# A change to a kernel

A Trainium2 kernel in raw Bass. Each change is traced through the code before it is run; then its result is given, and at the end why.

## The inputs

From the reference program:

~~~python
D_MODEL = 1024
BATCH = 1
SEQ = 256
DEPTH = 2
ROPE_THETA = 500000.0
EPS = 1e-6
NEG = -1e30
Q_BLOCK = 128
GROUP_WIDTH = D_MODEL // 4
D_MIX = 4 * GROUP_WIDTH
MLA_HEADS = 4
MLA_NOPE = 64
MLA_ROPE = 32
MLA_QK = MLA_NOPE + MLA_ROPE
MLA_V = GROUP_WIDTH // MLA_HEADS
MLA_Q_RANK = 256
MLA_KV_RANK = 128
CONV_WIDTH = 3
SG_CHUNK = 128
SG_GROUPS = 4
SG_GDIM = GROUP_WIDTH // SG_GROUPS
MOBA_HEADS = 4
MOBA_HD = GROUP_WIDTH // MOBA_HEADS
MOBA_ROT = MOBA_HD // 4
MOBA_BLOCK = 256
MOBA_TOPK = 3
SPLIT_SIZES = (
    MLA_Q_RANK, MLA_KV_RANK, MLA_ROPE, GROUP_WIDTH,
    GROUP_WIDTH, GROUP_WIDTH, GROUP_WIDTH, GROUP_WIDTH,
    GROUP_WIDTH, GROUP_WIDTH, GROUP_WIDTH,
    GROUP_WIDTH, GROUP_WIDTH, GROUP_WIDTH, GROUP_WIDTH,
)
D_IN = 3488
GRID_W = 64
N_HEADS = 16
HEAD_DIM = D_MODEL // N_HEADS
NA_ROWS = 8
NA_COLS = 16
NA_QCOLS = NA_COLS
NA_KCOLS = 2 * NA_COLS
GQA_KV_HEADS = 4
GQA_GROUP = N_HEADS // GQA_KV_HEADS
ROPE_THETA_2 = 10000.0
N_GROUPS = 4
TOP_K = 2
def setup_inputs(seed=0):
    out = dict(first_inputs(seed))
    for name, value in second_inputs(seed + 1).items():
        if name != "x":
            out[name + "_2"] = value
    return out
def setup_inputs(seed=0):
    import zlib
    import numpy as np
    out = dict(_drawn_inputs(seed))
    spreads = {}
    factors = {'mla_q_norm_g': 5.778,
     'mla_kv_norm_g': 4.991,
     'mla_q_g': 7.83,
     'mla_k_nope_g': 6.844,
     'mla_k_rope_g': 8.0,
     'sg_ln_g': 3.03,
     'sg_ln_b': 4.871,
     'moba_q_g': 7.915,
     'moba_k_g': 8.0,
     'ada_b_2': 4.471,
     'na_rpb_2': 7.134,
     'gqa_q_norm_2': 31.033,
     'gqa_k_norm_2': 29.135,
     'moe_b_group_2': 4.688,
     'moe_b_expert_2': 8.0}
    for name, (base, spread) in spreads.items():
        noise = np.random.default_rng([zlib.crc32(name.encode()), seed]).standard_normal(out[name].shape)
        drawn = base * np.exp(spread * noise) if base else spread * noise
        out[name] = __import__('jax').numpy.asarray(drawn.astype(out[name].dtype))
    for name, factor in factors.items():
        out[name] = (out[name] * factor).astype(out[name].dtype)
    return out
~~~

## The kernel

This version passes the check below. Parts that the changes do not touch are left out, as marked.

~~~python
import itertools
from contextlib import ExitStack
import numpy as np
import concourse.bass as bass
from concourse import mybir
F32 = mybir.dt.float32
I32 = mybir.dt.int32
ALU = mybir.AluOpType
ACT = mybir.ActivationFunctionType
AX = mybir.AxisListType.X
P = 128
NT = 2
D = 1024
# ... lines 14 to 31 left out
RING = 5
# ... lines 33 to 35 left out
NE = 32
NQ = NE // 4
# ... lines 38 to 62 left out
A_BIG, A_XN, A_HT, A_YT, A_WA, A_SS, A_EE, A_ET, A_ROWS, A_UQ, A_UKV, A_SGW, A_END = (
    0, 6976, 9024, 11072, 13120, 15168, 17216, 19264, 21312, 22912, 23680, 24192, 24896)
A_O, A_AG = 12288, 16384
class Engine:
    def __init__(self, e, sem):
        self.e, self.sem, self.n, self.past, self.last = e, sem, 0, {}, None
    def wait_ge(self, sem, value):
        if self.past.get(sem.name, 0) < value:
            self.past[sem.name] = value
            self.e.wait_ge(sem, value)
    def step(self, ins):
        ins.then_inc(self.sem, 1)
        self.n += 1
        self.last = (self.sem, self.n)
        return self.last
    def tell(self, ins, sem, value):
        ins.then_inc(sem, 1)
        self.last = (sem, value)
        return self.last
    def chain(self):
        if self.last:
            self.wait_ge(*self.last)
# ... lines 85 to 91 left out
def program(nc, A, out):
    with ExitStack() as ctx:
# ... lines 94 to 96 left out
        def sem(name):
            if name not in sems:
                sems[name] = ctx.enter_context(nc.semaphore("s_" + name))
            return sems[name]
        ring = sb("ring", [P, RING, 4096])
        AR = sb("AR", [P, A_END])
        X = sb("X", [P, NT, D])
# ... lines 104 to 126 left out
        ones = sb("ones", [P, 128])
# ... lines 128 to 164 left out
        ident = cst[:, K_ID:K_ID + 128]
# ... lines 166 to 196 left out
        GKT = BF[:, 5120:6144].rearrange("p (b n) -> p b n", b=4)
# ... lines 198 to 202 left out
        bn_s = st[:, 0:24].rearrange("p (t c n) -> p t c n", t=NT, c=2)
        bn_a = st[:, 24:28].rearrange("p (t n) -> p t n", t=NT)
        ACC = X
        XH = view(A_EE, NT, D)
        XG = [view(A_ET + 1024 * u, NC, 128) for u in range(2)]
        YS = view(A_ROWS, D)
        SEL = [[view(A_ROWS + 1024 + 256 * u + 128 * t, 4, CAP) for t in range(NT)] for u in range(2)]
        GS = [view(A_ROWS + 1536 + 256 * u, NT, 128) for u in range(2)]
        GST = [view(A_ROWS + 2048 + 256 * u, 256) for u in range(2)]
        AT = [view(A_ROWS + 2560 + 512 * u, 4, 128) for u in range(2)]
        AA = [view(A_AG + 128 * u, 128) for u in range(2)]
        SG = [view(A_AG + 256 + 128 * u, 128) for u in range(2)]
        LN_IN = YS, view(A_ET + 1024, D)
        LN_OUT = view(A_ET, D), view(A_ET + 1024, D)
        G2 = [mpart[:, 512 * j:512 * j + 512] for j in range(2)]
# ... lines 218 to 229 left out
        def filled(*name):
            b, n = RESULT[name]
            return sem(f"filled{b}"), n
        def drained(*name):
            b, n = RESULT[name]
            return sem(f"drained{b}"), n
        def bank(*name):
            return banks[RESULT[name][0]]
# ... lines 238 to 286 left out
                return sem("end"), 16 * (name[1] + 1)
# ... lines 288 to 291 left out
        def rows_of_four(i, f):
            return piece(("dn", i, NQ - 1, "row", f), 4, 1024)
        def ends_of_four(i, n):
            return slots[PIECE["dn", i, NQ - 1, "end", n][0]][:, 2048 * n:2048 * n + 2048].rearrange("p (c n) -> p c n", c=4)
# ... lines 296 to 341 left out
        def _(eng):
            pe = Engine(eng, sem("pe"))
            def begin(b, *name):
                if n_results[b]:
                    pe.wait_ge(sem(f"drained{b}"), n_results[b])
                n_results[b] += 1
                RESULT[name] = b, n_results[b]
                return banks[b]
            def end(ins, *name):
                ins.then_inc(filled(*name)[0], 1)
# ... lines 352 to 375 left out
            def total(m, b):
                o = begin(b, "adaT", m)
                pe.wait_ge(sem("ones"), 1)
# ... lines 379 to 383 left out
            def gate_rows(n, to, *name):
                o = [begin(to[h], *name, h) for h in range(2)]
                pe.wait_ge(sem("ones"), 1)
# ... lines 387 to 390 left out
            def router_sums(i, b):
                o = begin(b, "lsum", i)
                pe.wait_ge(sem("ones"), 1)
                pe.wait_ge(sem("lpart"), i + 1)
                end(product(o[:, 0:72], [(ones[:, :], LPART)]), "lsum", i)
            def first_layer(l):
# ... lines 397 to 416 left out
                def spatial():
                    o = begin(next_bank(), "spat", l)
                    pe.wait_ge(sem("ones"), 1)
# ... lines 420 to 432 left out
                def deviations():
                    o = begin(2, "rsb", l)
                    pe.wait_ge(sem("ones"), 1)
# ... lines 436 to 588 left out
            def common(i, f):
# ... lines 590 to 599 left out
                c0 = 256 * (q % 2)
# ... lines 601 to 613 left out
            def neighbourhood():
                def unit(f):
                    o = begin(next_bank(), "na", f)[:, 0:256]
                    kind, a = f[0], [int(x) for x in f[1:]]
                    if kind in "kq":
# ... lines 619 to 621 left out
                        c0 = 128 * (a[0] % 4)
                        ins = product(o[:, :], [(w[:, c, c0:c0 + 128], HT[:, c, :]) for c in range(NC)])
                    elif kind == "p":
# ... lines 625 to 628 left out
                        for x in range(2):
                            c0 = 128 * (b % 4 + x)
                            ins = product(o[:, 128 * x:128 * x + 128],
                                          [(w[:, c, c0:c0 + 128], HT[:, c, 128 * t:128 * t + 128]) for c in range(NC)])
                    else:
# ... lines 634 to 637 left out
                        c0 = 256 * (r % 2)
                        ins = product(o[:, :], [(HT[:, c, 128 * t:128 * t + 128], w[:, c, c0:c0 + 256]) for c in range(NC)])
# ... lines 640 to 642 left out
                columns(X, "mT", 0)
# ... lines 644 to 648 left out
                def fill():
                    for f in todo.pop(0):
                        if f[0] == "t":
                            total(int(f[1:]), next_bank())
                        elif f == "l":
                            router_sums(0, next_bank())
                        elif f[0] in "go":
# ... lines 656 to 667 left out
            def grouped():
                def unit(f):
                    o = begin(next_bank(), "gqa", f)
# ... lines 671 to 679 left out
                    elif kind == "K":
# ... lines 681 to 697 left out
                def fill():
                    if len(todo) == 3:
                        fill_bank[0] = [7, 0, 1]
                    for f in todo.pop(0):
                        if f == "l":
                            router_sums(1, next_bank())
                        elif f[0] in "go":
# ... lines 705 to 714 left out
            def logits(i, t):
                o = begin(2 + t, "rt", i, t)
# ... lines 717 to 719 left out
            def busy(n, b):
                pe.wait_ge(sem(f"drained{b}"), n_results[b])
                for _ in range(n):
                    eng.matmul(banks[b][:, :], ident, cst[:, K_TRI:K_TRI + 512], start=True, stop=True)
            def router(i):
# ... lines 725 to 727 left out
                up = cst[:, K_UP:K_UP + 128]
                o = begin(4, "pos", i)
                pe.wait_ge(sem("asg"), i + 1)
                eng.matmul(o[:, 0:32], up, R_ASG[:, 0, :], start=True, stop=True)
# ... lines 732 to 743 stand in the diff
                        o = begin(b, "xg", i, q, b)
                        pe.wait_ge(sem("xn"), 4 * i + 2)
                        pe.wait_ge(sem("sel"), 8 * i + q + 1)
                        for cc in range(4):
# ... lines 748 to 752 left out
                for q in range(NQ):
                    u = q % 2
                    def hidden(j):
                        o = begin(4, "aT", i, q, j)
                        pe.wait_ge(*drained("gu", i, q, j))
                        end(turn(o[:, 0:128], AA[j % 2]), "aT", i, q, j)
                    for j in range(4):
                        o = begin(2 + j % 2, "gu", i, q, j)
# ... lines 761 to 773 left out
                            if not m:
                                DONE[name] = pe.step(ins)
                        end(ins, "gu", i, q, j)
# ... lines 777 to 785 stand in the diff
                        ins = turn(o[:, 128 * t:128 * t + 128], GS[u][:, t, :])
                    end(ins, "gsT", i, q)
                    if i and not q:
                        gate_rows(3, (7, 1), "g2", 1)
# ... lines 790 to 798 stand in the diff
                            pe.wait_ge(*drained("aT", i, q, j))
                        for f in range(4):
                            for j in range(4):
                                name = "dn", i, q, j
                                w = piece(name, 4, 1024)[:, f, 512 * n:512 * n + 512]
                                pe.wait_ge(*loaded(*name))
                                ins = eng.matmul(o[32 * j:32 * j + 32, :], AT[u][:, j, 32 * f:32 * f + 32], w,
                                                 start=f == 0, stop=f == 3)
                                DONE[name] = filled("dn", i, q, n)
                        end(ins, "dn", i, q, n)
                    def down_rows():
                        o = [begin(5 + n, "dn", i, q, n) for n in range(2)]
                        for j in range(4):
                            pe.wait_ge(*drained("aT", i, q, j))
                        for f in range(3):
                            pe.wait_ge(*loaded("dn", i, q, "row", f))
                            for n in range(2):
                                for j in range(4):
                                    ins = eng.matmul(o[n][32 * j:32 * j + 32, :], AT[u][:, j, 32 * f:32 * f + 32],
# ... lines 818 to 830 stand in the diff
                            pe.wait_ge(*drained("dn", i, q, n))
                            pe.wait_ge(*drained("gsT", i, q))
# ... lines 833 to 847 stand in the diff
                for b in range(8):
                    eng.wait_ge(sem(f"drained{b}"), n_results[b])
                eng.wait_ge(sem("xn"), 4 * i + 2)
# ... lines 851 to 900 left out
        def _(eng):
            v = Engine(eng, sem("v"))
            def tt(o, a, b, op):
                return eng.tensor_tensor(o, a, b, op)
# ... lines 905 to 908 left out
            def stt(o, a, s, b, op0, op1):
                return eng.scalar_tensor_tensor(out=o, in0=a, scalar=s, in1=b, op0=op0, op1=op1)
            def red(o, a, op):
                return eng.tensor_reduce(o, a, AX, op)
            def free(ins, *name):
                return v.tell(ins, *drained(*name))
            def rope_tables():
# ... lines 916 to 922 left out
                def reduce_angle(dst, shift):
# ... lines 924 to 928 left out
                    v.step(ts(rk, rk, MAGIC, ALU.subtract))
                    v.chain()
                    v.step(stt(dst, rk, -C1, ang, ALU.mult, ALU.add))
                    v.chain()
                    v.step(stt(dst, rk, -C2, dst, ALU.mult, ALU.add))
                    v.chain()
                    v.step(stt(dst, rk, -C3, dst, ALU.mult, ALU.add))
# ... lines 936 to 943 left out
            def ada(steps):
                for _ in range(steps):
# ... lines 946 to 949 left out
                    if not c:
# ... lines 951 to 955 left out
                        continue
                    v.chain()
                    ins = stt(acc, w, ccol[:, c:c + 1], acc, ALU.mult, ALU.add)
# ... lines 959 to 963 left out
            def extract(m):
                i, k = divmod(m, 6)
                if not m:
                    v.wait_ge(sem("x"), 48)
                    v.step(red(one32[:, :], ident.rearrange("p (b k) -> p k b", b=4), ALU.add))
# ... lines 969 to 976 left out
                v.tell(stt(mod[:, i, 8 * k:8 * k + 8], dsum[:, :], 1.0 if k % 3 else 0.0, abc[:, i, 8 * k:8 * k + 8],
# ... lines 978 to 992 left out
            def first_layer(l):
# ... lines 994 to 1040 left out
                def spatial_shifts():
                    v.wait_ge(sem("in2"), 16 * (ADA_IN + DEPTH))
                    v.wait_ge(sem("x"), 48)
                    v.tell(tt(SGD, bcast(ident, 1, 4), bcast(sgb[:, l, :], 2, 128), ALU.mult), sem("sgd"), l + 1)
# ... lines 1045 to 1086 left out
                v.tell(ts(st[:, 32:34], st[:, 32:34], 1.0 / D, ALU.mult, EPS, ALU.add), sem("xvar"), l + 1)
# ... lines 1088 to 1239 left out
            def stats(t, c, src):
                return eng.bn_stats(bn_s[:, t, c, :], src[:, t, 512 * c:512 * c + 512])
            n_dev = [0]
            def deviation(t):
# ... lines 1244 to 1247 left out
                v.tell(ts(st[:, 28 + t:29 + t], bn_a[:, t, 1:2], LN_EPS, ALU.add), sem("lvar"), n_dev[0])
# ... lines 1249 to 1425 left out
            def router(i):
# ... lines 1427 to 1452 left out
                v.step(stt(l82, oh1, NEG, l8, ALU.mult, ALU.add))
# ... lines 1454 to 1458 left out
                v.tell(tt(eg, lg, bcast(mg, 2, 4), ALU.subtract), sem("eg"), i + 1)
                v.chain()
                v.tell(tt(e2, m2, m1, ALU.subtract), sem("e2"), i + 1)
                v.wait_ge(*filled("pos", i))
                free(stt(pm, bank("pos", i)[:, 0:64].rearrange("p (t e) -> p t e", t=NT), 1.0, R_ASG, ALU.add, ALU.mult), "pos", i)
# ... lines 1464 to 1480 left out
            def router_end(i, ohg, oh1):
# ... lines 1482 to 1485 left out
                v.step(stt(over[:, :, :], R_PM, CAP + 0.5, gates[:, :, :], ALU.is_gt, ALU.mult))
# ... lines 1487 to 1491 left out
            def experts(i, chosen):
# ... lines 1493 to 1508 left out
                for q in range(NQ):
                    u = q % 2
                    def hidden(j):
                        v.wait_ge(*filled("aT", i, q, j))
                        if q > 1:
                            v.wait_ge(*filled("dn", i, q - 2, 1))
                        free(eng.tensor_copy(AT[u][:, j, :], bank("aT", i, q, j)[:, 0:128]), "aT", i, q, j)
                    for j in range(4):
# ... lines 1517 to 1522 left out
                        elif q:
# ... lines 1524 to 1527 left out
                        if j != 2:
                            continue
                        if q > 1:
                            v.wait_ge(*filled("cb", i, q - 2, 1, 1))
# ... lines 1532 to 1539 left out
                        if q + 1 < NQ:
# ... lines 1541 to 1544 left out
                    v.wait_ge(*filled("gsT", i, q))
                    free(eng.tensor_copy(GST[u], bank("gsT", i, q)[:, 0:256]), "gsT", i, q)
                    hidden(3)
                    if q + 1 < NQ:
                        gather(q + 1)
                    def down(n):
                        v.wait_ge(*filled("dn", i, q, n))
                        v.wait_ge(*gates2(i, n))
                        if not q:
                            v.wait_ge(sem("fin"), i + 1)
                        if q:
                            v.wait_ge(*filled("cb", i, q - 1, n, 1))
                        free(tt(YS[:, 512 * n:512 * n + 512], bank("dn", i, q, n)[:, :], G2[n], ALU.mult), "dn", i, q, n)
                    def combine(n):
                        for t in range(NT):
                            o = ACC[:, t, 512 * n:512 * n + 512]
                            bk = bank("cb", i, q, n, t)
                            v.wait_ge(*filled("cb", i, q, n, t))
                            if q:
                                v.wait_ge(*drained("cb", i, q - 1, n, t))
                                free(tt(o, o, bk[:, :], ALU.add), "cb", i, q, n, t)
                            else:
                                v.wait_ge(sem("fin"), i + 1)
                                free(stt(o, o, ALPHA, bk[:, :], ALU.mult, ALU.add), "cb", i, q, n, t)
                        if q == NQ - 1:
                            for t in range(NT):
                                v.wait_ge(*drained("cb", i, q, n, t))
                                v.step(stats(t, n, ACC))
                    if q < NQ - 1:
                        down(0)
                        down(1)
# ... lines 1576 to 1593 stand in the diff
                eng.wait_ge(*v.last)
                for b in range(4):
                    eng.wait_ge(o_pe, b + 1)
                    for ci in range(2):
# ... lines 1598 to 1600 left out
                for ex in range(NE):
                    with eng.If(eng.value_load(cnt[0:1, ex:ex + 1]) > CAP):
                        k, k_pe, k_s = 8 + 12 * ex, 4 + 10 * ex, 2 * ex
                        for t in range(NT):
# ... lines 1605 to 1607 left out
                            own.step(stt(O_GU[1], banks[1][:, :], over[:, t, ex:ex + 1], O_GU[0], ALU.mult, ALU.mult))
                            eng.wait_ge(o_pe, k_pe + 5 * t + 3)
                            own.step(eng.tensor_copy(O_AT, banks[2][:, :].rearrange("p (c k) -> p c k", c=4)))
                            for n in range(2):
                                o = ACC[:, t, 512 * n:512 * n + 512]
                                eng.wait_ge(o_v, k + 6 * t + 2 + 2 * n)
                                eng.wait_ge(o_pe, k_pe + 5 * t + 4 + n)
                                own.step(tt(O_GU[1], banks[3][:, :], G2[n], ALU.mult))
# ... lines 1616 to 1620 left out
                eng.wait_ge(o_v, 8 + 12 * NE)
                for t in range(NT):
                    for c in range(2):
                        own.step(stats(t, c, ACC))
# ... lines 1625 to 1638 stand in the diff
                    ins = stt(X[:, t, :], X[:, t, :], st2[:, t:t + 1], LN_OUT[1], ALU.mult, ALU.add)
                    if i + 1 < DEPTH:
                        v.tell(ins, sem("xn"), 3 + t)
                    else:
                        v.tell(ins, sem("xl"), t + 1)
            for l in range(DEPTH):
                first_layer(l)
            for i in range(DEPTH):
                if i:
                    grouped()
# ... lines 1649 to 1655 stand in the diff
            def act(o, a, f, **kw):
                return eng.activation(o, a, f, **kw)
            def free(ins, *name):
                return s.tell(ins, *drained(*name))
            def even_columns(tag, i, scale):
                for b in (0, 2):
                    s.wait_ge(*filled(tag, i, b))
                    for ci in range(2):
                        c = 2 * b + ci
                        ins = act(HT[:, c, :], bank(tag, i, b)[:, ci * 256:ci * 256 + 256], ACT.Copy, scale=scale[:, c:c + 1])
# ... lines 1666 to 1669 left out
            def first_layer(l):
                todo = list(FILL[l])
                def settle():
                    for f in todo.pop(0) if todo else ():
# ... lines 1674 to 1679 left out
                        elif f[:-1] == "qk":
                            t = int(f[-1])
                            s.wait_ge(*filled("in", l, "qk", t))
                            free(act(BIG[:, t, MQ:MQ + 512], bank("in", l, "qk", t)[:, :], ACT.Copy, scale=st2[:, 48 + t:49 + t]),
                                 "in", l, "qk", t)
                        elif f[:-1] in SEG and (f[0], int(f[1])) in PLAIN:
                            seg, o = f[0], SEG[f[0]]
                            s.wait_ge(*filled("in", l, seg, 0))
                            for t in range(NT):
                                ins = act(BIG[:, t, o:o + 256], bank("in", l, seg, 0)[:, 256 * t:256 * t + 256], ACT.Copy,
# ... lines 1690 to 1698 left out
                for t in range(NT):
                    ins = act(JUNK, X[:, t, :], ACT.Square, accum_out=st[:, 32 + t:33 + t])
# ... lines 1701 to 1708 left out
                free(act(BIG[:, 0, CQ:CQ + 416], bank("in", l, "cq", 0)[:, 0:416], ACT.Copy, scale=st2[:, 48:49]), "in", l, "cq", 0)
# ... lines 1710 to 1726 left out
                free(act(QF[:, 0, :], bank("q", l, 0)[:, 0:384], ACT.Copy), "q", l, 0)
                s.wait_ge(*filled("kv", l, 0))
                free(act(KV[:, 0, :], bank("kv", l, 0)[:, :], ACT.Copy), "kv", l, 0)
# ... lines 1730 to 1745 left out
                for i, dst in enumerate((QAT, KAT)):
                    s.wait_ge(*filled("hT", l, i, 0))
                    free(act(dst[:, 0:2, :], bank("hT", l, i, 0)[0:96, :].rearrange("p (h n) -> p h n", h=2), ACT.Copy),
                         "hT", l, i, 0)
                s.wait_ge(*filled("dT", l, 0))
                free(act(WA[:, 0:512], bank("dT", l, 0)[:, :], ACT.Copy), "dT", l, 0)
# ... lines 1752 to 1755 left out
            def attend(tag, settle):
                groups = GROUPS[tag]
                n = len(groups)
                for i in range(n + 2):
                    if 1 <= i <= n:
# ... lines 1761 to 1766 left out
                        for a in range(4):
# ... lines 1768 to 1775 left out
                            elif a == 3:
# ... lines 1777 to 1783 left out
                    if i >= 2:
                        j, g, u = i - 2, groups[i - 2], i % 2
                        for b in range(g["nk"] // 128):
# ... lines 1787 to 1789 left out
                            free(act(ET[u][:, 4 * b:4 * b + 4, :], bank("pT", tag, j, b)[:, :].rearrange("p (i k) -> p i k", i=4),
                                     ACT.Copy), "pT", tag, j, b)
# ... lines 1792 to 1794 left out
            def outputs(tag, j):
                t, g = divmod(j, 4)
                s.wait_ge(*filled("o", tag, j))
                free(act(YT[:, 2 * g:2 * g + 2, 128 * t:128 * t + 128],
                         bank("o", tag, j)[:, 0:256].rearrange("p (x n) -> p x n", x=2), ACT.Copy), "o", tag, j)
# ... lines 1800 to 1811 left out
            def raw_cols(i, t):
                s.wait_ge(sem("comb"), i + 1)
                s.wait_ge(*filled("nT", 2 * i, t, 0))
                for c in range(4):
                    ins = act(HT[:, c, 128 * t:128 * t + 128], bank("nT", 2 * i, t, 0)[:, 128 * c:128 * c + 128], ACT.Copy,
# ... lines 1817 to 1821 left out
            def normed(i, t):
                s.wait_ge(*filled("pT", TAG[i], 7, 1))
                s.wait_ge(sem("shift"), 2 * i + t + 1)
                s.tell(act(XH[:, t, :].rearrange("p (c k) -> p c k", c=NC), X[:, t, :].rearrange("p (k c) -> p c k", c=NC),
                           ACT.Identity, bias=st2[:, 52 + t:53 + t], scale=st2[:, t:t + 1]), sem("xn"), 4 * i + t + 1)
            def gate_rows(i, name, o):
                for h in range(2):
                    s.wait_ge(*filled(name, i, h))
                    free(act(o[:, 512 * h:512 * h + 512], bank(name, i, h)[:, :], ACT.Copy), name, i, h)
# ... lines 1831 to 1835 left out
            def neighbourhood():
# ... lines 1837 to 1847 left out
                def take(f):
# ... lines 1849 to 1851 left out
                    if kind == "k":
                        ins = act(NKT[:, a[0], :], o[:, :], ACT.Copy)
                    elif kind == "q":
                        ins = act(NQT[:, a[0], :], o[:, :], ACT.Copy, scale=0.125)
                    elif kind == "p":
                        t, b = a
                        ins = act(NQT[:, b:b + 2, 128 * t:128 * t + 128], o[:, :].rearrange("p (b n) -> p b n", b=2),
                                  ACT.Copy, scale=0.125)
                    else:
                        t, r = a
                        ins = act(NVV[:, t, 256 * r:256 * r + 256], o[:, :], ACT.Copy)
# ... lines 1863 to 1866 left out
                def settle():
                    for f in todo.pop(0):
                        if f == "g":
                            gate_rows(0, "g1", GB_)
                        elif f[0] not in "tlo":
# ... lines 1872 to 1874 left out
            def grouped():
# ... lines 1876 to 1878 left out
                def take(f):
                    o, t = bank("gqa", f), int(f[-1])
                    s.wait_ge(*filled("gqa", f))
                    if f[0] in "Kr":
                        dst = GKT[:, :, 128 * t:128 * t + 128] if f[0] == "K" else \
                            GQT[:, 4 * int(f[1]):4 * int(f[1]) + 4, 128 * t:128 * t + 128]
                        free(act(dst, o[:, :].rearrange("p (b n) -> p b n", b=4), ACT.Copy), "gqa", f)
# ... lines 1886 to 1888 left out
                    free(act(x, o[:, :], ACT.Copy), "gqa", f)
# ... lines 1890 to 1903 left out
            def router(i):
                if not i:
                    gate_rows(0, "g2", mpart)
                s.chain()
                eg, e2 = rt(104, NT, 4), rt(90, NT)
                s.wait_ge(sem("eg"), i + 1)
# ... lines 1910 to 1920 stand in the diff
                    if q == 1:
                        s.wait_ge(sem("fin"), i + 1)
                    if q > 1:
# ... lines 1924 to 1932 left out
                for q in range(NQ):
                    for j in range(4):
                        n = 32 * i + 4 * q + j
                        s.wait_ge(*filled("gu", i, q, j))
                        if j > 1:
                            s.wait_ge(*drained("gu", i, q, j - 2))
# ... lines 1939 to 1953 stand in the diff
                for ex in range(NE):
                    with eng.If(eng.value_load(cnt[0:1, ex:ex + 1]) > CAP):
                        for t in range(NT):
# ... lines 1957 to 1979 left out
        def _(eng):
            g = Engine(eng, sem("g"))
            def tt(o, a, b, op):
                return eng.tensor_tensor(o, a, b, op)
# ... lines 1984 to 1986 left out
            def small(dst, src, name):
                eng.dma_start(dst, src).then_inc(sem(name), 16)
            def layer_loads(l):
                small(rows[:, 0:R_CW], A["rows"][l:l + 1, 0:R_CW].to_broadcast([P, R_CW]), f"lay{l}")
                small(rows[:, R_LG:R_END], A["rows"][l:l + 1, R_LG:R_END].to_broadcast([P, R_END - R_LG]), f"lay{l}")
                with nc.allow_non_contiguous_dma(reason="a channel's taps at its partition"):
                    small(cw[:, l, :], A["rows"][l, R_CW:R_LG].rearrange("(j p) -> p j", p=P), f"lay{l}")
                small(wuq, A["mla_w_uq"][l].rearrange("(p c) n -> p c n", p=P), f"lay{l}")
# ... lines 1995 to 2001 stand in the diff
                g.wait_ge(sem("raw"), 2 * i + 2)
                norm_row(2 * i, 0, LN_IN[0])
            def norm_after(i):
                for n in range(2):
                    g.wait_ge(*filled("gu", i, NQ - 2 + n, 3))
                    norm_row(2 * i + 1, n, LN_OUT[n])
            n_var = [0]
            def deviation(t):
                n_var[0] += 1
# ... lines 2011 to 2019 stand in the diff
                    g.wait_ge(sem("xn"), 4 * i + t + 1)
                    g.step(tt(x[t], XH[:, t, :].rearrange("p (c k) -> p k c", c=NC),
                              LN_IN[0].rearrange("p (k c) -> p k c", c=NC), ALU.mult))
                g.chain()
                g.step(tt(X[:, 0, :], X[:, 0, :], LN_IN[1], ALU.add))
                g.tell(tt(X[:, 1, :], X[:, 1, :], LN_IN[1], ALU.add), sem("fin"), i + 1)
# ... lines 2026 to 2050 left out
            g.tell(eng.memset(ones[:, :], 1.0), sem("ones"), 1)
            small(posi[:, :], A["positions"], "in")
            small(qng[:, :, :], A["mla_q_norm_g"], "in")
            small(kvg[:, :, :], A["mla_kv_norm_g"], "in")
            small(ccol[:, :], A["c"], "in")
            small(cst[:, K_TRI:K_END], A["cst"][:, K_TRI:K_END], "in")
            g.wait_ge(*loaded("in", 0, "cq"))
            layer_loads(0)
            small(sgb[:, :, :], A["sg_b"], "in2")
            small(abc[:, :, :], A["ada_b_cols"], "in2")
            small(br[:, :, :], A["moe_b"].unsqueeze(0).to_broadcast([P, DEPTH, 36]), "in2")
            for i in range(DEPTH):
                small(wr[:, i, :, :], A["moe_wr"][i].rearrange("(p c) n -> p c n", p=P), "in2")
            small(qkn[:, :], A["gqa_qk_norm"].unsqueeze(0).to_broadcast([P, 128]), "in2")
# ... lines 2065 to 2069 left out
            for w, name in enumerate(("ln_g", "ln_b")):
                small(LNC[:, w], A[name].rearrange("i k (p c) -> p (i k) c", c=NC), "lnc")
            g.wait_ge(*drained("o", ("mix", 1), 3))
            for n in range(2):
                small(BB[:, n, :], A["na_bias"][n], f"nab{n}")
            for n in range(2, 8):
                g.wait_ge(*drained("s", "na", n - 2, 1))
                small(BB[:, n % 2, :], A["na_bias"][n], f"nab{n % 2}")
# ... lines 2078 to 2084 left out
            for n, f in enumerate(ROPED):
# ... lines 2086 to 2096 left out
        def _(eng):
            sp = Engine(eng, sem("sp"))
            def load(dst, src, *name):
                held = BEFORE[name]
                s, _ = PIECE[name]
                if held in PARTS:
                    parts, first = PARTS[held]
                    h = dst.shape[1] // parts
                    for k in range(parts):
# ... lines 2106 to 2109 left out
                        eng.dma_start(dst[:, h * k:h * k + h, :], src[:, h * k:h * k + h, :]).then_inc(sem(f"slot{s}"), 16)
# ... lines 2111 to 2113 left out
                eng.dma_start(dst, src).then_inc(sem(f"slot{s}"), 16)
# ... lines 2115 to 2119 left out
            def overflow_loads(i):
                o_pe = sem(f"o_pe{i}")
                for ex in range(NE):
                    with eng.If(eng.value_load(cnt[0:1, ex:ex + 1]) > CAP):
                        eng.wait_ge(o_pe, 4 + 10 * ex)
                        for m, w in enumerate(("moe_w_gate", "moe_w_up", "moe_w_down")):
                            dst = slots[RING + m].rearrange("p (c n) -> p c n", n=512 if m < 2 else 1024)
                            eng.dma_start(dst, A[w][i, ex].rearrange("(p c) n -> p c n", p=P)).then_inc(sem(f"ow{m}{i}"), 16)
# ... lines 2128 to 2135 left out
            eng.dma_start(cst[:, 0:K_S1], A["cst"][:, 0:K_S1]).then_inc(sem("x"), 16)
            eng.dma_start(ng[:, :, :], A["norm_g"]).then_inc(sem("x"), 16)
            eng.dma_start(X[:, :, :], A["x"].rearrange("(t p) d -> p t d", p=P)).then_inc(sem("x"), 16)
            n_ada = itertools.count()
            def ada(n):
                i, j = divmod(n, 12)
                rect(A["ada_w"][i], 512 * j, 512, "ada", n)
            for l in range(DEPTH):
                for f in LOADS[l]:
                    if f == "cq":
                        rect(A["w_in"][l], CQ, 416, "in", l, f)
                    elif f == "ada":
# ... lines 2148 to 2159 left out
            for i in range(DEPTH):
# ... lines 2161 to 2179 left out
                for q in range(NQ):
# ... lines 2181 to 2184 left out
                    for k in down_pieces(q):
# ... lines 2186 to 2193 left out
                        else:
                            eng.dma_start(ends_of_four(i, 1), four[:, 3, :, 512:1024]).then_inc(sem("end"), 16)
# ... lines 2196 to 2198 left out
            for t in range(NT):
                sp.wait_ge(sem("xl"), t + 1)
                eng.dma_start(out[P * t:P * t + P, :], X[:, t, :]).then_inc(sem("out"), 16)
# ... lines 2202 to 2287 left out
~~~

## The check

Each version is built for the chip and then run in the instruction-level simulator with its race detector on. The run must end, and the outputs must be finite and agree with the reference within bounds. A version can fail by a data race, a semaphore race, a deadlock, NaN or inf, wrong values, a read of memory that it has not written, or a refusal by the build. The simulator fills memory that was never written with NaN and refuses most reads of bytes that still belong to an earlier tile.

## Change 1, to the kernel above

~~~diff
--- before.py
+++ after.py
@@ -732,12 +732,6 @@
                 end(product(o[:, 32:64], [(up, R_ASG[:, 1, :]), (ones[:, :], R_ASG[:, 0, :])]), "pos", i)
                 o = begin(7, "ct", i)
                 end(product(o[:, 0:32], [(ones[:, :], R_ASG[:, 0, :]), (ones[:, :], R_ASG[:, 1, :])]), "ct", i)
-            def norm_row(k, w, dst, to):
-                for h in range(2):
-                    o = begin(to[h], "row", k, w, h)
-                    pe.wait_ge(sem("ones"), 1)
-                    pe.wait_ge(sem(f"row{k}{w}"), 16)
-                    end(eng.matmul(o[:, :], ones[0:1, :], dst[0:1, 512 * h:512 * h + 512], start=True, stop=True), "row", k, w, h)
             def experts(i):
                 def gather(q):
                     for b in range(2):
@@ -777,9 +771,6 @@
                         DONE[name] = filled("gu", i, q, j)
                         if j:
                             hidden(j - 1)
-                        elif not q:
-                            norm_row(2 * i, 1, LN_IN[1], (0, 1))
-                            norm_row(2 * i, 0, LN_IN[0], (5, 7))
                     o = begin(4, "gsT", i, q)
                     pe.wait_ge(sem("gs"), 8 * i + q + 1)
                     for t in range(NT):
@@ -790,9 +781,6 @@
                     hidden(3)
                     if q + 1 < NQ:
                         gather(q + 1)
-                    else:
-                        norm_row(2 * i + 1, 0, LN_OUT[0], (0, 1))
-                        norm_row(2 * i + 1, 1, LN_OUT[1], (2, 3))
                     def down(n):
                         o = begin(5 + n, "dn", i, q, n)
                         for j in range(4):
@@ -818,13 +806,34 @@
                                                      rows_of_four(i, f)[:, j, 512 * n:512 * n + 512], start=f == 0, stop=False)
                             DONE["dn", i, q, "row", f] = pe.step(ins)
                         return o
-                    def down_end(o, n):
+                    def down_end(o, n, widths):
                         pe.wait_ge(*loaded("dn", i, q, "end", n))
-                        for j in range(4):
-                            ins = eng.matmul(o[n][32 * j:32 * j + 32, :], AT[u][:, j, 96:128], ends_of_four(i, n)[:, j, :],
-                                             start=False, stop=True)
+                        c0 = 0
+                        for c in widths:
+                            for j in range(4):
+                                ins = eng.matmul(o[n][32 * j:32 * j + 32, c0:c0 + c], AT[u][:, j, 96:128],
+                                                 ends_of_four(i, n)[:, j, c0:c0 + c], start=False, stop=c0 + c == 512)
+                            c0 += c
+                            if c0 < 512:
+                                ins.then_inc(sem("quarter"), 1)
                         end(ins, "dn", i, q, n)
                         DONE["dn", i, q, "end", n] = filled("dn", i, q, n)
+                    def begin_sums():
+                        o = []
+                        for t in range(NT):
+                            o.append(begin((2, 3)[t], "cb", i, q, 1, t))
+                            pe.wait_ge(*drained("cb", i, q - 1, 1, t))
+                            eng.matmul(o[t][:, :], ident, ACC[:, t, 512:1024], start=True, stop=False)
+                        return o
+                    def end_sums(o):
+                        pe.wait_ge(*drained("gsT", i, q))
+                        for c0 in (0, 256):
+                            pe.wait_ge(*(drained("dn", i, q, 1) if c0 else (sem("ysq"), i + 1)))
+                            for t in range(NT):
+                                ins = eng.matmul(o[t][:, c0:c0 + 256], GST[u][:, 128 * t:128 * t + 128],
+                                                 YS[:, 512 + c0:768 + c0], start=False, stop=c0 > 0)
+                                if c0:
+                                    end(ins, "cb", i, q, 1, t)
                     def combine(n):
                         for t in range(NT):
                             o = begin((7, 4, 2, 3)[2 * n + t], "cb", i, q, n, t)
@@ -833,15 +842,17 @@
                             end(eng.matmul(o[:, :], GST[u][:, 128 * t:128 * t + 128], YS[:, 512 * n:512 * n + 512],
                                            start=True, stop=True), "cb", i, q, n, t)
                     if q == NQ - 1:
+                        sums = begin_sums()
                         o = down_rows()
-                        down_end(o, 0)
+                        down_end(o, 0, (512,))
                         combine(0)
-                        down_end(o, 1)
+                        down_end(o, 1, (256, 256))
+                        end_sums(sums)
                     else:
                         down(0)
                         down(1)
                         combine(0)
-                    combine(1)
+                        combine(1)
             def overflow(i):
                 o_pe, o_v, o_s = sem(f"o_pe{i}"), sem(f"o_v{i}"), sem(f"o_s{i}")
                 own = Engine(eng, o_pe)
@@ -1576,18 +1587,33 @@
                         combine(0)
                         combine(1)
                         continue
-                    def end():
-                        for n in range(2):
-                            down(n)
-                            combine(n)
+                    def end(stored):
+                        down(0)
+                        combine(0)
+                        v.wait_ge(*filled("cb", i, q - 1, 1, 1))
+                        v.wait_ge(sem("quarter"), i + 1)
+                        v.tell(tt(YS[:, 512:768], bank("dn", i, q, 1)[:, 0:256], G2[1][:, 0:256], ALU.mult), sem("ysq"), i + 1)
+                        v.wait_ge(*filled("dn", i, q, 1))
+                        free(tt(YS[:, 768:1024], bank("dn", i, q, 1)[:, 256:512], G2[1][:, 256:512], ALU.mult), "dn", i, q, 1)
+                        for t in range(NT):
+                            o = bank("cb", i, q, 1, t)[:, :]
+                            v.wait_ge(*filled("cb", i, q, 1, t))
+                            if stored:
+                                free(eng.tensor_copy(ACC[:, t, 512:1024], o), "cb", i, q, 1, t)
+                                v.chain()
+                                v.step(stats(t, 1, ACC))
+                            else:
+                                v.step(eng.bn_stats(bn_s[:, t, 1, :], o))
                     v.wait_ge(sem("cnt"), i + 1)
-                    kept = v.n, dict(v.past), v.last
+                    kept = v.n, dict(v.past), v.last, n_dev[0]
                     with eng.If(eng.value_load(cnt[0:1, NE:NE + 1]) > CAP):
-                        end()
+                        end(True)
                         overflow(i)
-                    v.n, v.past, v.last = kept
+                        last_norm(i, True)
+                    v.n, v.past, v.last, n_dev[0] = kept
                     with eng.Else():
-                        end()
+                        end(False)
+                        last_norm(i, False)
             def overflow(i):
                 o_pe, o_v, o_s = sem(f"o_pe{i}"), sem(f"o_v{i}"), sem(f"o_s{i}")
                 own = Engine(eng, o_v)
@@ -1625,14 +1651,17 @@
                 eng.wait_ge(o_v, O_V_END)
                 eng.wait_ge(o_s, O_S_END)
                 eng.wait_ge(o_pe, O_PE_END)
-            def last_norm(i):
+            def last_norm(i, stored):
                 for t in range(NT):
                     deviation(t)
-                for n in range(2):
-                    for h in range(2):
-                        v.wait_ge(*drained("row", 2 * i + 1, n, h))
+                v.wait_ge(sem(f"row{2 * i + 1}"), 32)
                 for t in range(NT):
-                    v.step(stt(X[:, t, :], X[:, t, :], bn_a[:, t, 0:1], LN_OUT[0], ALU.subtract, ALU.mult))
+                    if stored:
+                        v.step(stt(X[:, t, :], X[:, t, :], bn_a[:, t, 0:1], LN_OUT[0], ALU.subtract, ALU.mult))
+                        continue
+                    v.step(stt(X[:, t, 0:512], X[:, t, 0:512], bn_a[:, t, 0:1], LN_OUT[0][:, 0:512], ALU.subtract, ALU.mult))
+                    free(stt(X[:, t, 512:1024], bank("cb", i, NQ - 1, 1, t)[:, :], bn_a[:, t, 0:1], LN_OUT[0][:, 512:1024],
+                             ALU.subtract, ALU.mult), "cb", i, NQ - 1, 1, t)
                 v.chain()
                 for t in range(NT):
                     v.wait_ge(sem("lrs"), n_dev[0] - 1 + t)
@@ -1649,7 +1678,6 @@
                 else:
                     neighbourhood()
                 experts(i, router(i))
-                last_norm(i)
         @block.scalar
         def _(eng):
             s = Engine(eng, sem("a"))
@@ -1910,11 +1938,6 @@
                 s.tell(act(eg, eg, ACT.Exp), sem("xeg"), i + 1)
                 s.wait_ge(sem("e2"), i + 1)
                 s.tell(act(e2, e2, ACT.Exp), sem("xe2"), i + 1)
-            def norm_row(k, w, dst):
-                for h in range(2):
-                    s.wait_ge(*filled("row", k, w, h))
-                    ins = act(dst[:, 512 * h:512 * h + 512], bank("row", k, w, h)[:, :], ACT.Copy)
-                    free(ins, "row", k, w, h)
             def experts(i):
                 def gather(q):
                     s.wait_ge(*filled("xg", i, q, 0))
@@ -1939,15 +1962,10 @@
                         elif q:
                             s.wait_ge(*drained("gu", i, q - 1, j + 2))
                         s.tell(act(SG[j % 2], bank("gu", i, q, j)[:, 0:128], ACT.Silu), sem("silu"), n + 1)
-                        if not (q or j):
-                            norm_row(2 * i, 1, LN_IN[1])
-                            norm_row(2 * i, 0, LN_IN[0])
                     if i and not q:
                         gate_rows(1, "g2", mpart)
                     if q + 1 < NQ:
                         gather(q + 1)
-                norm_row(2 * i + 1, 0, LN_OUT[0])
-                norm_row(2 * i + 1, 1, LN_OUT[1])
             def overflow(i):
                 o_pe, o_v, o_s = sem(f"o_pe{i}"), sem(f"o_v{i}"), sem(f"o_s{i}")
                 own = Engine(eng, o_s)
@@ -1995,7 +2013,7 @@
                 small(wukv, A["mla_w_ukv"][l], f"lay{l}")
                 small(sgw, A["sg_w"][l], f"lay{l}")
             def norm_row(k, n, dst):
-                small(dst[0:1, :], A[("ln_g", "ln_b")[n]][k // 2, k % 2:k % 2 + 1, :], f"row{k}{n}")
+                small(dst, A[("ln_g", "ln_b")[n]][k // 2, k % 2:k % 2 + 1, :].to_broadcast([P, D]), f"row{k}")
             def norm_before(i):
                 g.wait_ge(*drained("o", TAG[i], 7))
                 norm_row(2 * i, 1, LN_IN[1])
@@ -2011,9 +2029,7 @@
                 g.wait_ge(sem("lvar"), n_var[0])
                 rsqrt(st2[:, t:t + 1], st[:, 28 + t:29 + t], "lrs", n_var[0])
             def finish(i):
-                for n in range(2):
-                    for h in range(2):
-                        g.wait_ge(*drained("row", 2 * i, n, h))
+                g.wait_ge(sem(f"row{2 * i}"), 32)
                 g.wait_ge(sem("sel"), 8 * i + 1)
                 x = [X[:, t, :].rearrange("p (k c) -> p k c", c=NC) for t in range(NT)]
                 for t in range(NT):
~~~

### Trace

**1. Hunks in order.**
- PE `norm_row` goes: four ones-row broadcasts and their `begin`s on banks 0, 1, 5, 7 and 0, 1, 2, 3.
- `down_end` takes `widths`, adds sem `quarter`, and may split bank 6 (`begin(5 + n)`, n=1) at column 256.
- `begin_sums`/`end_sums` are new: banks 2 and 3, `ident`, `ACC`, `GST`, `YS`, sem `ysq`.
- PE last trip: sums, rows, end 0, combine 0, end 1 split, end sums.
- Vector `end(stored)`: two halves of YS 512:1024; bn_stats from SBUF or PSUM. `last_norm` moves into both branches, and `n_dev` is kept.
- `last_norm(stored)` waits `row{2i+1}` at 32 and reads X or PSUM.
- ACT `norm_row` goes.
- GpSimd `norm_row` is now a broadcast DMA to 128 partitions with sem `row{k}`; `finish` waits 32.

**2. Broadcast loads.** `norm_row` runs twice per k, each `.then_inc(sem(name), 16)` through `small`. The total is 32, and the readers wait for 32. Can two DMAs in flight on one semaphore mislead a wait? Only an intermediate value could; 32 is the whole sum. For k=2i, `g.wait_ge(sem(f"row{2 * i}"), 32)` precedes the multiplies with `LN_IN`. For k=2i+1, `v.wait_ge(sem(f"row{2 * i + 1}"), 32)` precedes the reads of `LN_OUT`. The names 0 to 3 are distinct over both layers.

**3. Tenants of those bytes.** `LN_OUT[0]` is `view(A_ET, D)`, the same bytes as XG[0]. Its DMA waits `filled("gu", i, 6, 3)`, the last product on XG[0]. `LN_OUT[1]` is XG[1] and waits `filled("gu", i, 7, 3)`. `LN_IN[1]` is also XG[1]: gather(1) writes it after `if q == 1: s.wait_ge(sem("fin"), i + 1)`, and `fin` is told after the add. `LN_IN[0]` is YS: vector `down` at q=0 waits `fin`. The DMA now fills all partitions early instead of one row; its waits, `drained("o", TAG[i], 7)` and `raw`, are unchanged. Earlier tenants of A_ROWS are in left-out lines, so nothing is claimed there.

**4. `begin_sums`.** At q=7 the banks are (2, 3). `begin` waits `drained2` and `drained3` up to their last users, gu(7,2) and gu(7,3), both consumed before `hidden(3)` completes. It then waits `drained("cb", i, 6, 1, t)`, told by `tt(o, o, bk)` writing ACC[:, t, 512:1024]. So ACC is complete before it is read. `ident` gives ident.T @ ACC = ACC. `start=True` covers 512 columns in all four quadrants; `end_sums` adds 0:256 and then 256:512 with `start=False`. The bits are set, so both halves accumulate. The two groups are in different banks. ALPHA was applied at q=0, so no scale is missing.

**5. YS halves.** Before writing YS[:, 512:768], vector waits `filled("cb", i, 6, 1, 1)`, so PE has finished its reads. PE reads 512:768 after `ysq` = i+1 and 768:1024 after `drained("dn", i, 7, 1)`. `ysq` gets one increment per layer, because only one branch runs. Data flow closes. Is there a cycle? PE sends `quarter` before waiting `ysq`; vector needs only `quarter` for that. No cycle.

**6. Branch counts.** Does the sem `v` total differ between branches? If: combine(0) gives 2 stats steps, the loop gives 2 `v.step(stats...)`, and last_norm gives one step per t. Else: 2, 2 `v.step(bn_stats)`, one step per t. `deviation` is the same code, with `n_dev[0]` restored. `overflow` uses `own`. The cb drains are one per bank in each branch: in `end(True)`, or in `last_norm(i, False)`. PE's overflow waits all eight `drained`, and the stored path tells them before `overflow(i)`. Equal and live.

**7. `last_norm(False)`.** Chain waits only on the last `free`, t=1. Are X[:, 0, :] and the first halves finished? The Trainium skill's VectorE page says a held-off successor starts after the pipe empties, and reports that one intervening DVE op removes the stale read; the PSUM page calls VectorE's queue strict FIFO. The t=0 writes come before the t=1 `free` on VectorE, so the chain's wait on that `free` covers them. X[:, 1, 0:512] is written before that `free` too, and the wait on that op's completion covers it. X 512:1024 is written after `filled("cb", i, 7, 1, t)`, which follows PE's read of ACC. The PSUM input is one tensor and LN_OUT is in SBUF: legal. bn_stats reads 512 fp32 of PSUM: legal.

**8. The split of bank 6.** In `down_end(o, 1, (256, 256))`, trip one issues four matmuls to `o[1][32j:32j+32, 0:256]`, one per quadrant, and the j=3 one carries `ins.then_inc(sem("quarter"), 1)`. Trip two starts at once with c0=256: four matmuls into `o[1][32j:32j+32, 256:512]`. No wait stands between the trips; the only PE wait in the function, `loaded(..."end", n)`, comes before both.
Vector meanwhile does `v.wait_ge(sem("quarter"), i + 1)` and issues `tt(YS[:, 512:768], bank("dn", i, q, 1)[:, 0:256], ...)` on all 128 partitions. `begin(5 + n, ...)` with n=1 makes that bank 6.
Does anything keep the two apart? `filled("dn", i, 7, 1)` is waited only after this read. The earlier waits, `filled("cb", i, 6, 1, 1)` and those in down(0)/combine(0), precede PE's second trip and do not bound it. PE waits for vector only later, at `ysq` in `end_sums`. So PE writes columns 256:512 of bank 6 while VectorE may read columns 0:256 of bank 6, in the same quadrants.
The bytes are disjoint, but the PSUM page states that a TensorE write and a VectorE read of one bank and quadrant collide even at disjoint columns, and that the guard must go by bank × quadrant. The read is released exactly when the second trip starts, so overlap is the intended effect.

**9. Could vector be late enough?** Vector may still be in combine(0), in which case PE finishes first. That is timing and not an order. In the ordinary path vector usually waits for the end-1 pieces. The earlier form waited `filled("dn", i, q, 1)` before any read of bank 6, so this exposure is new. The same lines are in both branches.

**10. Banks 2 and 3.** Both are read by vector only after `filled("cb", i, 7, 1, t)`, told on the c0=256 matmul of that t. Bank 3's last matmul may run while vector reads bank 2: different banks. No second conflict.

**11. Weighing.** Arithmetic, semaphore totals, branch balance and tenancy close on the printed lines. A fault stays: unordered PE write and VectorE read in bank 6, once per layer. A detector that judges PSUM by bank reports it as a data race; one that judges by bytes would let it through, which leaves some chance of passing. The forecast is a PSUM bank conflict at `quarter`.

Verdict before the run: it fails with a data race (chance of passing: 35 in 100).

### Result

The version failed with a data race.

~~~text
PsumBankConflict: PSUM bank conflict (core 0): DVE READ(bk6) and the earlier PE WRITE(bk6) both use PSUM bank 6, partitions 0-31, and nothing orders them: the earlier instruction is PE instruction #3779 and engine DVE is only synchronized with PE instructions through #3778.
Prior Instruction I-4364 :  PE Matmult out=[dt.float32@bk6_set+256:[[512, 32], [1, 256]]] in=[dt.float32@ring_set+10496:[[20480, 128], [1, 256]], dt.float32@AR_set+24480:[[24896, 128], [1, 32]]] start_tensor_calc=False stop_tensor_calc=True tile_size=(128, 32) tile_position=(0, 0) 
Current Instruction I-15591 : DVE TensorTensor wait:S[s_quarter]>=1 out=[dt.float32@AR_set+21824:[[24896, 128], [1, 256]]] in=[dt.float32@bk6_set:[[512, 128], [1, 256]], dt.float32@mpart_set+512:[[1024, 128], [1, 256]]] op=AluOpType.mult  update:S[s_ysq]++1
~~~

## Trying a fix

Step 8 found this fault. PE instruction #3779, quadrant 0's matmul into `bk6_set+256`, is unordered with the DVE read of `bk6_set` columns 0 to 255, which `s_quarter` released after #3778. The halves need separate banks; waiting for `filled` would lose the overlap.

~~~diff
--- before.py
+++ after.py
@@ -796,13 +796,14 @@
                         end(ins, "dn", i, q, n)
                     def down_rows():
-                        o = [begin(5 + n, "dn", i, q, n) for n in range(2)]
+                        o = [begin((5, 6, 0)[n], "dn", i, q, n) for n in range(3)]
                         for j in range(4):
                             pe.wait_ge(*drained("aT", i, q, j))
                         for f in range(3):
                             pe.wait_ge(*loaded("dn", i, q, "row", f))
-                            for n in range(2):
+                            for b, n, c0, c in ((0, 0, 0, 512), (2, 1, 0, 256), (1, 1, 256, 256)):
                                 for j in range(4):
-                                    ins = eng.matmul(o[n][32 * j:32 * j + 32, :], AT[u][:, j, 32 * f:32 * f + 32],
-                                                     rows_of_four(i, f)[:, j, 512 * n:512 * n + 512], start=f == 0, stop=False)
+                                    ins = eng.matmul(o[b][32 * j:32 * j + 32, c0:c0 + c], AT[u][:, j, 32 * f:32 * f + 32],
+                                                     rows_of_four(i, f)[:, j, 512 * n + c0:512 * n + c0 + c],
+                                                     start=f == 0, stop=False)
                             DONE["dn", i, q, "row", f] = pe.step(ins)
                         return o
@@ -811,10 +812,11 @@
                         c0 = 0
                         for c in widths:
+                            b = n if c0 + c == 512 else 2
                             for j in range(4):
-                                ins = eng.matmul(o[n][32 * j:32 * j + 32, c0:c0 + c], AT[u][:, j, 96:128],
-                                                 ends_of_four(i, n)[:, j, c0:c0 + c], start=False, stop=c0 + c == 512)
+                                ins = eng.matmul(o[b][32 * j:32 * j + 32, c0:c0 + c], AT[u][:, j, 96:128],
+                                                 ends_of_four(i, n)[:, j, c0:c0 + c], start=False, stop=True)
                             c0 += c
                             if c0 < 512:
-                                ins.then_inc(sem("quarter"), 1)
+                                end(ins, "dn", i, q, 2)
                         end(ins, "dn", i, q, n)
                         DONE["dn", i, q, "end", n] = filled("dn", i, q, n)
@@ -829,5 +831,5 @@
                         pe.wait_ge(*drained("gsT", i, q))
                         for c0 in (0, 256):
-                            pe.wait_ge(*(drained("dn", i, q, 1) if c0 else (sem("ysq"), i + 1)))
+                            pe.wait_ge(*drained("dn", i, q, 1 if c0 else 2))
                             for t in range(NT):
                                 ins = eng.matmul(o[t][:, c0:c0 + 256], GST[u][:, 128 * t:128 * t + 128],
@@ -1592,6 +1594,6 @@
                         combine(0)
                         v.wait_ge(*filled("cb", i, q - 1, 1, 1))
-                        v.wait_ge(sem("quarter"), i + 1)
-                        v.tell(tt(YS[:, 512:768], bank("dn", i, q, 1)[:, 0:256], G2[1][:, 0:256], ALU.mult), sem("ysq"), i + 1)
+                        v.wait_ge(*filled("dn", i, q, 2))
+                        free(tt(YS[:, 512:768], bank("dn", i, q, 2)[:, 0:256], G2[1][:, 0:256], ALU.mult), "dn", i, q, 2)
                         v.wait_ge(*filled("dn", i, q, 1))
                         free(tt(YS[:, 768:1024], bank("dn", i, q, 1)[:, 256:512], G2[1][:, 256:512], ALU.mult), "dn", i, q, 1)
~~~

Columns 0 to 255 now accumulate in bank 0, which has no `xg` left to hold after trip 7, so PE's later writes to bank 6 meet no reader. `begin`, `end` and `free` count bank 0 once per layer, and `free` stands in both branches. New risk: left-out users of bank 0's counts. A second fault may lie in `last_norm`, the PSUM statistics or layer 1, which the first run never reached. Chance of passing: 80 in 100.

The patched version passed the check.

The pass confirms that separate banks remove the conflict. The patch cures the fault: the early multiply reads bank 0 while PE writes bank 6 (the patched version was not run on a chip). It keeps the overlap and gives up bank 0 and, for n=1, the unsplit `rows_of_four` matmuls. "After trip 7" is inexact: `gather(7)` is issued in trip 6. The hunks were not tested singly.

## Why change 1 failed

The PSUM page gives the rule: guard by bank × quadrant, not by address. Before the change, the wait for `filled("dn", i, q, 1)` before any read of that bank kept the two engines apart.

A chip is exposed too (not run): the page measured `PSUM_COLLISION` and mostly wrong read data for overlapping TensorE writes and VectorE reads, disjoint columns included. Harm needs the two to overlap in time.

The trace in hindsight. The forecast of the trace was right. Step 8 decided it by finding no wait between the two trips and the shared bank and quadrants.

Step 5 is false in "vector needs only `quarter` for that": vector also waits `filled("cb", i, q - 1, 1, 1)`, after `down(0)` and `combine(0)`. PE issues what these need before the second trip, so the finding of no cycle stands.

Step 8 is false in "released exactly when the second trip starts": the release is the completion of the first trip's j=3 matmul, and nothing ties the next matmul's start to it.

Step 9's remark on where vector "usually" stands is a guess. The first result settles step 11's doubt: between these two engines the detector judges PSUM by bank and quadrant, not by bytes.

To carry over. When a change signals part of a PSUM bank as ready so that VectorE or ScalarE can start early, check whether TensorE still writes any column of that bank in the same quadrants without an order. If it does, and the overlap is to stay, the parts need separate banks or separate quadrants.
